# A change to a kernel

A Trainium2 kernel in Tile. Each change is traced through the code before it is run; then its result is given, and at the end why.

## The inputs

From the reference program:

~~~python
D_MODEL = 1024
BATCH = 1
SEQ = 1024
DEPTH = 2
DEC_BATCH = 8
DEC_SEQ = 8
PAST_LEN = 8192
PAGE_SIZE = 128
GLA_HEADS = 4
GLA_DK = D_MODEL // 2
GLA_DV = D_MODEL
GLA_DK_HEAD = GLA_DK // GLA_HEADS
GLA_DV_HEAD = GLA_DV // GLA_HEADS
GATE_RANK = 16
GATE_TAU = 16.0
GLA_CHUNK = 64
WINDOWS = (128, 512, 2048)
DILATIONS = (1, 4, 16)
N_GROUPS = 3
HEAD_DIM = 64
HEADS_PER_GROUP = D_MODEL // HEAD_DIM
KV_HEADS = 4
Q_PER_KV = HEADS_PER_GROUP // KV_HEADS
Q_BLOCK = 128
N_BUCKETS = 32
MAX_EXACT = 16
MAX_DISTANCE = 2048
D_FF = -(-8 * D_MODEL // (3 * 256)) * 256
EPS = 1e-6
kernel_name = 'yoco_gla_dilated_swa_decode_step'
_drawn_inputs = setup_inputs
def setup_inputs(seed: int = 0) -> dict:
    key = jax.random.key(seed)
    ks = jax.random.split(key, 20)
    n_a = DEPTH // 2
    n_b = DEPTH - n_a
    f32 = jnp.float32
    nrm = lambda k, shp, sc: jax.random.normal(k, shp, f32) * sc
    x_prompt = nrm(ks[0], (BATCH, SEQ, D_MODEL), 1.0)
    x_sample = nrm(ks[1], (DEC_BATCH, DEC_SEQ, D_MODEL), 1.0)
    state_gla = nrm(ks[2], (n_a, DEC_BATCH, GLA_HEADS, GLA_DK_HEAD, GLA_DV_HEAD), 0.5)
    cache_win1 = nrm(ks[3], (DEC_BATCH, min(WINDOWS[0], PAST_LEN), 2, KV_HEADS, HEAD_DIM), 1.0)
    cache_win2 = nrm(ks[4], (DEC_BATCH, min(WINDOWS[1], PAST_LEN), 2, KV_HEADS, HEAD_DIM), 1.0)
    cache_win3 = nrm(ks[5], (DEC_BATCH, min(WINDOWS[2], PAST_LEN), 2, KV_HEADS, HEAD_DIM), 1.0)
    norm_g = 1.0 + nrm(ks[6], (DEPTH, 4, D_MODEL), 0.02)
    w_in_a = nrm(ks[7], (n_a, D_MODEL, 2 * GLA_DK + 2 * GLA_DV + GATE_RANK), D_MODEL ** -0.5)
    w_a2 = nrm(ks[8], (n_a, GATE_RANK, GLA_DK), GATE_RANK ** -0.5)
    b_a = nrm(ks[9], (n_a, GLA_DK), 0.1)
    g_onorm = 1.0 + nrm(ks[10], (n_a, GLA_DV_HEAD), 0.02)
    w_o_a = nrm(ks[11], (n_a, GLA_DV, D_MODEL), GLA_DV ** -0.5)
    g_kv = 1.0 + nrm(ks[12], (D_MODEL,), 0.02)
    w_kv = nrm(ks[13], (D_MODEL, N_GROUPS * 2 * KV_HEADS * HEAD_DIM), D_MODEL ** -0.5)
    w_q_b = nrm(ks[14], (n_b, D_MODEL, N_GROUPS * HEADS_PER_GROUP * HEAD_DIM), D_MODEL ** -0.5)
    w_o_b = nrm(ks[15], (n_b, HEADS_PER_GROUP * HEAD_DIM, D_MODEL), (HEADS_PER_GROUP * HEAD_DIM) ** -0.5)
    rel_bias = nrm(ks[16], (N_BUCKETS, N_GROUPS * HEADS_PER_GROUP), 0.1)
    w_gate_up = nrm(ks[17], (DEPTH, D_MODEL, 2 * D_FF), D_MODEL ** -0.5)
    w_down = nrm(ks[18], (DEPTH, D_FF, D_MODEL), D_FF ** -0.5)
    return {'x_prompt': x_prompt, 'x_sample': x_sample, 'state_gla': state_gla,
            'cache_win1': cache_win1, 'cache_win2': cache_win2, 'cache_win3': cache_win3,
            'norm_g': norm_g, 'w_in_a': w_in_a, 'w_a2': w_a2, 'b_a': b_a, 'g_onorm': g_onorm,
            'w_o_a': w_o_a, 'g_kv': g_kv, 'w_kv': w_kv, 'w_q_b': w_q_b, 'w_o_b': w_o_b,
            'rel_bias': rel_bias, 'w_gate_up': w_gate_up, 'w_down': w_down}
def setup_inputs(seed=0):
    import zlib
    import numpy as np
    out = dict(_drawn_inputs(seed))
    spreads = {}
    factors = {'g_kv': 2.885}
    for name, (base, spread) in spreads.items():
        noise = np.random.default_rng([zlib.crc32(name.encode()), seed]).standard_normal(out[name].shape)
        drawn = base * np.exp(spread * noise) if base else spread * noise
        out[name] = __import__('jax').numpy.asarray(drawn.astype(out[name].dtype))
    for name, factor in factors.items():
        out[name] = (out[name] * factor).astype(out[name].dtype)
    return out
~~~

## The kernel

This version passes the check below. Parts that the changes do not touch are left out, as marked.

~~~python
from contextlib import ExitStack
import concourse.bass as bass
import concourse.tile as tile
from concourse import mybir
from concourse._compat import with_exitstack
F32 = mybir.dt.float32
F32R = mybir.dt.float32r
U8 = mybir.dt.uint8
AF = mybir.ActivationFunctionType
ALU = mybir.AluOpType
P = 128
D = 1024
KD = 8
SEQ = 1024
NB = 8
NS = 8
TOK = SEQ + NB * NS
EPS = 1e-6
CH = [(0, 384), (384, 384), (768, 320)]
TT = [[0, 128, 256], [0, 128, 256], [0, 128, 192]]
DFF = 2816
NHC = DFF // P
QSCALE = 128 ** -0.5
LEVELS = [64, 32, 16, 8, 4, 2, 1]
DIL = [1, 4, 16]
WIN = [128, 512, 2048]
NEG = -1e30
ORDER = [2, 1, 0]
LEAD = 10
EARLY = 4
MRATE = 0.65
ML = 0.65
AHEAD = 1
LATE = 1
FIRST = 5
OUTAT = 0
SUMS = 4
ORD = 1
BQ = "sync"
BO = "sync"
BT = 0
BD = 0
LASTSQ = 0
FTAG = ["aux"] * 3 + ["mm"] * 3
NEWY = 1
TICK = 4
FF = (2, 0)
SMC = 15
OSQ = (0, 0, 0)
HIF = 0
CPF = 0
GATES = 1
BANKS = dict(gq=["mm"], qk=["aux"], kpp=["nrm"], pp=["nrm", "mx"], po=["mx"], sa=["aux"], spp=["aux"], spo=["aux"], mpo=["aux"])
CLASSES = [1, 4, 8]
class Weights:
    def __init__(self, k, ahead=2):
        self.k, self.ahead = k, ahead
        self.plan, self.made, self.at = [], [], 0
    def add(self, src, shape, gain=None, cols=None):
        self.plan.append((src, shape, gain, cols))
        return len(self.plan) - 1
    def _make(self):
        k, nc = self.k, self.k.nc
        src, (a, b), gain, cols = self.plan[len(self.made)]
        n = len(self.made)
        st = k.base.tile([P, D], F32, name=f"ws{n}", tag="ws", bufs=k.nws)
        h = k.base.tile([P, D], F32R, name=f"wh{n}", tag="wh", bufs=k.nw)
        l = k.base.tile([P, D], F32R, name=f"wl{n}", tag="wl", bufs=k.nw)
        v = [t[:, :a * b].rearrange("p (a b) -> p a b", b=b) for t in (st, h, l)]
        w = b if cols is None else cols
        with k.tc.high_priority() if n > FIRST else ExitStack():
# ... lines 72 to 76 left out
            if cols is not None:
                zero = k.zeros.to_broadcast([P, a, b - w])
                nc.vector.tensor_copy(v[1][:, :, w:], zero)
                nc.vector.tensor_copy(v[2][:, :, w:], zero)
# ... lines 81 to 83 left out
            else:
                for i in range(a):
                    g = gain(i)
                    nc.scalar.activation(v[1][:, i], v[0][:, i], AF.Copy, scale=g)
                    nc.vector.scalar_tensor_tensor(
                        out=v[2][:, i], in0=v[0][:, i], scalar=g, in1=v[1][:, i].bitcast(F32),
                        op0=ALU.mult, op1=ALU.subtract)
        self.made.append((v[1], v[2]))
    def get(self, n):
        while len(self.made) <= min(n + self.ahead, len(self.plan) - 1):
            self._make()
        return self.made[n]
class Kern:
    def __init__(self, ctx, tc, ins, outs, dbg):
        self.ctx, self.tc, self.nc = ctx, tc, tc.nc
        self.i, self.o, self.dbg = ins, outs, dbg
        self.nws, self.nw = 2, 8
        self.three, self.free, self.turn = True, False, 0
        self.pace = None
        self.n = 0
    def nm(self, s):
        self.n += 1
        return f"{s}_{self.n}"
    def ps(self, tag):
        if tag == "mm" and self.three:
            self.turn = (self.turn + 1) % 3
            tag = "mx" if self.turn == 2 else "mm"
        if tag in BANKS:
            ring = BANKS[tag]
            self.turn += 1
            tag = ring[self.turn % len(ring)]
        return self.psum.tile([P, 512], F32, name=self.nm(tag), tag=tag, bufs={"mm": 2, "mx": 1, "aux": 4, "nrm": 1}[tag])
    def U(self, c, dt=F32R):
        n = CH[c][1]
        t = "U" if n == 384 else "U2"
        return self.base.tile([P, n], dt, name=self.nm("u"), tag=t, bufs=32 if n == 384 else 16)
    def Y(self, c, full=False):
        n = 384 if full else CH[c][1]
        t = "Y" if n == 384 else "Y2"
        return self.pool.tile([P, n], F32, name=self.nm("y"), tag=t, bufs=self.bufs[t])
    def T(self, dt=F32):
        return self.pool.tile([P, 384], dt, name=self.nm("t"), tag="T", bufs=self.bufs["T"])
    def H(self, dt=F32):
        return self.pool.tile([P, 384], dt, name=self.nm("h"), tag="H", bufs=self.bufs["H"])
    def small(self, w=4):
        return self.base.tile([P, 8], F32, name=self.nm("s"), tag="small", bufs=9)[:, :w]
    def mmc(self, chain, *args, **kw):
        m = self.nc.tensor.matmul(*args, **kw)
        if chain:
            self.after(m, chain[-1])
        chain.append(m.ins.name)
    def after(self, m, name):
        self.tc.add_manual_dep(
            m.ins, name, mybir.DependencyInfo(mybir.DependencyClass.NoSync, mybir.DependencyReason.DATA), reason="order")
    def mm3(self, out, w, x, start, stop):
        mm = self.nc.tensor.matmul
        m = mm(out, lhsT=w[0], rhs=x[0], start=start, stop=False)
        if self.pace and start is not None:
            self.after(m, self.pace)
        mm(out, lhsT=w[0], rhs=x[1], start=False, stop=False)
        mm(out, lhsT=w[1], rhs=x[0], start=False, stop=stop)
    def gemm(self, *args, **kw):
        for _ in self.gemm_steps(*args, **kw):
            pass
    def gemm_steps(self, ps, unit, u, c, n0, n=P, kk=None):
        nt = CH[c][1]
        w = self.W.get(unit)
        for k in range(KD):
            self.mm3(ps[:, :nt], (w[0][:, k, n0:n0 + n], w[1][:, k, n0:n0 + n]),
                     (u[k][c][0][:, :nt], u[k][c][1][:, :nt]), k == 0, k == KD - 1)
            yield
    def squares(self, sqs, src, n, k, own=None):
        nc = self.nc
        t = own or self.T()
        nc.scalar.activation(t[:, :n], src, AF.Square)
        if k % SUMS:
            nc.vector.tensor_add(sqs[-1][:, :n], sqs[-1][:, :n], t[:, :n])
        else:
            sqs.append(t)
    def rstd_col(self, acc, c, width, p):
        nc = self.nc
        accs = acc if isinstance(acc, list) else [acc]
        for x, a in enumerate(accs):
            for j, t0 in enumerate(TT[c]):
                nc.tensor.matmul(p[:, 384 + j:385 + j], lhsT=a[:, t0:t0 + P], rhs=self.ones,
                                 start=x == 0 and j == 0, stop=x == len(accs) - 1 and j == 2)
        ms, r = self.small(3), self.small(3)
        nc.vector.tensor_scalar(ms, p[:, 384:387], 1.0 / width, EPS, ALU.mult, ALU.add)
        nc.gpsimd.tensor_tensor(out=r, in0=ms, in1=self.mhalf[:, :3], op=ALU.pow)
        return r
    def rstd(self, acc, c, width):
        p = self.ps("nrm")
        r = self.rstd_col(acc, c, width, p)
        for j, t0 in enumerate(TT[c]):
            self.nc.tensor.transpose(p[:, t0:t0 + P], r[:, j:j + 1].to_broadcast([P, P]), self.ident)
        return p
    def split_u(self, src, c):
        nc, n = self.nc, CH[c][1]
        h, l = self.U(c), self.U(c)
        nc.scalar.activation(h, src[:, :n], AF.Copy)
        nc.vector.tensor_sub(l, src[:, :n], h.bitcast(F32))
        return h, l
    def prenorm(self, u, hs, acc, c, g, rb=None):
        nc, n = self.nc, CH[c][1]
        rb = rb or self.rstd(acc, c, D)
        for k in range(KD):
            t = self.T()
            if g is None:
                nc.vector.tensor_mul(t[:, :n], hs[k][:, :n], rb[:, :n])
            else:
                nc.vector.scalar_tensor_tensor(
                    out=t[:, :n], in0=hs[k][:, :n], scalar=self.gain(g, k), in1=rb[:, :n],
                    op0=ALU.mult, op1=ALU.mult)
            u[k][c] = self.split_u(t, c)
    def gain(self, row, k):
        return self.gains[:, row * KD + k:row * KD + k + 1]
    def residual(self, c, own=False):
        hs = []
        for k in range(KD):
            t = self.H()[:, :CH[c][1]] if own else self.U(c, F32)
            self.nc.sync.dma_start(out=t, in_=self.hT[c][k])
            hs.append(t)
        return hs
    def postnorm(self, ys, acc, c, g, hs, keep):
        nc, n = self.nc, CH[c][1]
        rb = self.rstd(acc, c, D)
        sq = []
        for k in range(KD):
            x = y = ys[k][:, :n]
            if not keep and c < 2 and NEWY:
                ys[k] = self.Y(c)
                y = ys[k][:, :n]
            nc.vector.scalar_tensor_tensor(out=y, in0=x, scalar=self.gain(g, k), in1=rb[:, :n], op0=ALU.mult, op1=ALU.mult)
            add = nc.vector if k in (1, 3, 5, 7) else nc.gpsimd
            add.tensor_add(y, y, hs[k])
            self.squares(sq, y, n, k)
            if keep:
                nc.sync.dma_start(out=self.hT[c][k], in_=y)
        return sq
    def setup(self):
        nc, tc, ctx = self.nc, self.tc, self.ctx
        self.base = ctx.enter_context(tc.tile_pool(name="base", bufs=1))
        self.psum = ctx.enter_context(tc.tile_pool(name="psum", bufs=1, space=bass.MemoryType.PSUM))
        b = self.base
        self.ident = b.tile([P, P], F32, name="ident")
        nc.sync.dma_start(out=self.ident, in_=self.i["c_ident"])
        self.mask8 = b.tile([P, NB], F32, name="mask8")
        self.ones = b.tile([P, 1], F32, name="ones")
        nc.vector.memset(self.ones, 1.0)
        self.mhalf = b.tile([P, 4], F32, name="mhalf")
        nc.vector.memset(self.mhalf, -0.5)
        self.zeros = b.tile([P, 1, 1], F32, name="zeros")
        nc.vector.memset(self.zeros, 0.0)
        self.hT = [[tc.dram_tile([P, n], F32, name=f"hT{c}_{k}") for k in range(KD)] for c, (_, n) in enumerate(CH)]
        self.oT = [[tc.dram_tile([P, n], F32, name=f"oT{c}_{k}") for k in range(KD)] for c, (_, n) in enumerate(CH)]
        self.bT = [[tc.dram_tile([P, n], F32, name=f"bT{h}_{c}") for c, (_, n) in enumerate(CH)] for h in range(4)]
        self.bs = []
        self.rT = [[tc.dram_tile([P, n], F32, name=f"rT{c}_{k}") for k in range(KD)] for c, (_, n) in enumerate(CH)]
        dt = tc.dram_tile
        self.hr = [[dt([P, D], F32, name=f"hr{c}_{j}") for j in range(3)] for c in range(3)]
        self.kvs = [dt([SEQ, 512], F32, name=f"kvs{g}") for g in range(3)]
        self.kvn = [dt([NB * NS, 512], F32, name=f"kvn{g}") for g in range(3)]
        self.ext = [dt([16, 384], F32, name=f"ext{g}") for g in range(6)]
        self.og = [[dt([2, P, SEQ], F32, name=f"og{g}_{c}") for c in range(4)] for g in range(3)]
        self.sts = [[dt([SEQ, 8], F32, name=f"sts{g}_{c}") for c in range(4)] for g in range(3)]
        self.qs = [[dt([4, 64, 64], F32, name=f"qs{g}_{c}") for c in range(4)] for g in range(3)]
        self.os = [dt([P, NB * P], F32, name=f"os{g}") for g in range(3)]
        self.sml = b.tile([P, 3, 2, NB], F32, name="sml")
        self.gains = b.tile([P, 78], F32, name="gains")
        self.W = Weights(self)
        self.shifts = self.cache_shifts()
        W, i = self.W, self.i
        def col(src, n0, n=P):
            return W.add(src[:, n0:n0 + n].rearrange("(k p) n -> p k n", p=P), (KD, P), cols=None if n == P else n)
        def col4(src, k0, n0, gain=None):
            return W.add(src[k0 * P:(k0 + 4) * P, n0:n0 + 256].rearrange("(k p) n -> p k n", p=P), (4, 256), gain)
        def col2(src, k0, n0, gain=None):
            return W.add(src[k0 * P:(k0 + 2) * P, n0:n0 + 512].rearrange("(k p) n -> p k n", p=P), (2, 512), gain)
        def row(src, k):
            return W.add(src[k * P:(k + 1) * P, :].rearrange("p (a n) -> p a n", a=1), (1, D))
        w_in = i["w_in_a"][0]
        self.u_a = col(w_in, 3072, 16)
        self.u_q, self.u_k, self.u_v = [0] * 4, [0] * 4, [0] * 4
        for h in range(4):
            self.u_q[h] = col(w_in, h * P)
            self.u_k[h] = col(w_in, 512 + h * P)
            self.u_v[h] = [col4(w_in, k0, 1024 + h * 256) for k0 in (0, 4)]
        self.u_r = [col(w_in, 2048 + m * P) for m in range(8)]
        self.u_g, self.u_u, self.u_d = [0, 0], [0, 0], [0, 0]
        self.ffn_units(0, col, row)
        gkv = lambda k0: (lambda j: self.gain(8, k0 + j))
        gq = lambda k0: (lambda j: self.gain(4, k0 + j))
        self.u_kv = [[col2(i["w_kv"], k0, g * 512, gkv(k0)) for k0 in (0, 2, 4, 6)] for g in range(3)]
        self.u_cq = {}
        for g in ORDER:
# ... lines 279 to 282 left out
    def ffn_units(self, l, col, row):
        i = self.i
        if l == 0:
            self.u_o = [col(i["w_o_a"][0], m * P) for m in range(8)]
        gu, dn = i["w_gate_up"][l], i["w_down"][l]
        self.u_g[l], self.u_u[l], self.u_d[l] = [0] * NHC, [0] * NHC, [0] * NHC
        for m in range(NHC // 2):
            for c in (2 * m, 2 * m + 1):
                self.u_g[l][c] = col(gu, c * P)
                self.u_u[l][c] = col(gu, DFF + c * P)
            for c in (2 * m, 2 * m + 1):
                self.u_d[l][c] = row(dn, c)
    def params(self):
        nc = self.nc
        st = self.H()
        nc.scalar.dma_start(out=st[0:64, :P], in_=self.i["norm_g"].rearrange("l f (k p) -> (l f k) p", p=P))
        nc.scalar.dma_start(out=st[64:72, :P], in_=self.i["g_kv"].rearrange("(k p) -> k p", p=P))
        nc.scalar.dma_start(out=st[72:76, :P], in_=self.i["b_a"].rearrange("o (k p) -> (o k) p", p=P))
        nc.scalar.dma_start(out=st[76:78, :P], in_=self.i["g_onorm"].rearrange("o (k p) -> (o k) p", p=P))
        pt = self.ps("aux")
        nc.tensor.transpose(pt[:, :78], st[0:78, :P], self.ident[0:78, 0:78])
        nc.scalar.activation(self.gains, pt[:, :78], AF.Copy)
    def params2(self):
        nc = self.nc
        self.lmask = self.pool.tile([P, 6, P], U8, name="lmask")
        for x in range(2):
            lm = self.H()
            nc.scalar.dma_start(out=lm, in_=self.i["c_lmask"][:, x * 384:(x + 1) * 384])
            nc.vector.tensor_copy(self.lmask[:, 3 * x:3 * x + 3].rearrange("p l i -> p (l i)"), lm)
        self.wa2 = [self.H(), self.H()]
        for c in range(3):
            for e in range(2):
                nc.scalar.dma_start(out=self.wa2[e][32 * c:32 * c + 16, :256], in_=self.i["w_a2"][0][:, e * 256:(e + 1) * 256])
        nc.sync.dma_start(out=self.mask8, in_=self.i["c_mask8"])
    def bias_rows(self):
        nc = self.nc
        rb = self.H()
        nc.scalar.dma_start(out=rb[0:32, :48], in_=self.i["rel_bias"])
        nc.vector.memset(rb[32:33, :48], NEG)
        ohs = []
        for x in range(6):
            ohs.append(self.H())
            getattr(nc, BQ).dma_start(out=ohs[x][0:33], in_=self.i["c_onehot"][x])
        for x in range(6):
            g, oh = x % 3, ohs[x]
            pb = self.ps("aux")
            nc.tensor.matmul(pb[0:16, :384], lhsT=rb[0:33, g * 16:(g + 1) * 16], rhs=oh[0:33], start=True, stop=True)
            t = self.T() if BT else self.H()
            if BD:
# ... lines 332 to 335 left out
    def cache_shifts(self):
        res = []
        for g, parts in ((2, 8), (1, 2), (0, 1)):
            n = (WIN[g] - NS) // parts
            for b in range(NB):
                to = self.o[7 + g][b].rearrange("w k c d -> w (k c d)")
                src = self.i[f"cache_win{g + 1}"][b].rearrange("w k c d -> w (k c d)")
                res += [(to[x * n:(x + 1) * n], src[NS + x * n:NS + (x + 1) * n]) for x in range(parts)]
        return res
    def load_x(self, c):
        nc, t0 = self.nc, CH[c][0]
        xs, parts = [], []
        for j in range(3):
            if c == 2 and j == 2:
                src, r = self.i["x_sample"].rearrange("b s d -> (b s) d"), 64
            else:
                src, r = self.i["x_prompt"][0, t0 + j * P:t0 + (j + 1) * P], P
            views = []
            if c == 0:
                row = self.wslot("wl" if (j + c) % 2 else "wh")
                nc.sync.dma_start(out=row, in_=src)
            for x, n0 in enumerate(range(0, D, 384)):
                w = min(384, D - n0)
                if c == 0:
# ... lines 360 to 367 left out
    def x_norm(self, c, parts):
        nc = self.nc
        sums = self.base.tile([P, 9], F32, name=self.nm("xq"))
        for r, w, v, x in parts:
            nc.scalar.activation(self.T()[0:r, :w], v, AF.Square, accum_out=sums[0:r, x:x + 1])
        ms, r = self.small(3), self.small(3)
        if c == 2:
            nc.vector.memset(sums[64:128, 6:9], 1.0)
        nc.vector.tensor_reduce(out=ms, in_=sums.rearrange("p (j x) -> p j x", x=3), op=ALU.add, axis=mybir.AxisListType.X)
        nc.vector.tensor_scalar(ms, ms, 1.0 / D, EPS, ALU.mult, ALU.add)
        nc.gpsimd.tensor_tensor(out=r, in0=ms, in1=self.mhalf[:, :3], op=ALU.pow)
        return r
    def turn_x(self, c, xs):
# ... lines 381 to 384 left out
        for k in range(KD):
            pt = self.ps("aux")
            for j in range(3):
                m = 64 if (c == 2 and j == 2) else P
                nc.tensor.transpose(pt[:, j * P:j * P + m], xs[j][k], self.ident[0:m, 0:m])
            h = self.Y(c)
            nc.vector.tensor_copy(h[:, :n], pt[:, :n])
            nc.sync.dma_start(out=self.hT[c][k], in_=h[:, :n])
            hs.append(h)
        p = self.ps("nrm")
        for j in range(3):
            m = 64 if (c == 2 and j == 2) else P
            nc.tensor.transpose(p[:, j * P:j * P + m], r[0:m, j:j + 1].to_broadcast([m, P]), self.ident[0:m, 0:m])
        return hs, p
    def evac(self, ps, c, scale=None):
        nc, n = self.nc, CH[c][1]
        t = self.Y(c)
        with self.tc.high_priority():
            nc.scalar.activation(t[:, :n], ps[:, :n], AF.Copy, scale=1.0 if scale is None else scale)
        return t
    def proj_v(self, u, h, c, vs):
        nc, n = self.nc, CH[c][1]
        vs += [self.Y(c, full=True) for _ in range(2)]
        wv = [self.W.get(x) for x in self.u_v[h]]
        for j, t0 in enumerate(TT[c]):
            ps = self.ps("mm")
            for k in range(KD):
                w = wv[k // 4]
                self.mm3(ps[:, :256], (u[k][c][0][:, t0:t0 + P], u[k][c][1][:, t0:t0 + P]),
                         (w[0][:, k % 4], w[1][:, k % 4]), k == 0, k == KD - 1)
                yield
# ... lines 416 to 418 left out
    def gates(self, h, cs):
        nc = self.nc
        tm = []
        for c in cs:
            n = CH[c][1]
            pz = self.ps("aux")
            nc.tensor.matmul(pz[:, :n], lhsT=self.wa2[h // 2][32 * c:32 * c + 16, h % 2 * P:(h % 2 + 1) * P],
                             rhs=self.aT[32 * c:32 * c + 16, :n], start=True, stop=True)
            t, m = self.T(), self.T()
            ba = self.gains[:, 72 + h:73 + h]
            nc.scalar.activation(t[:, :n], pz[:, :n], AF.Abs, bias=ba)
            nc.vector.tensor_scalar(m[:, :n], pz[:, :n], ba, 0.0, ALU.add, ALU.min)
            x = nc.scalar.activation(t[:, :n], t[:, :n], AF.Exp, scale=-1.0)
            tm.append((t, m))
        last = x.ins.name
        for c, (t, m) in zip(cs, tm):
# ... lines 435 to 440 left out
            for s0, w in segs:
                nc.vector.tensor_tensor_scan(out=b[:, s0:s0 + w], data0=m[:, s0:s0 + w], data1=t[:, s0:s0 + w],
                                             initial=0.0, op0=ALU.add, op1=ALU.subtract)
            if h:
                nc.sync.dma_start(out=self.bT[h][c], in_=b[:, :n])
            else:
                self.bs.append(b)
    def gate(self, h, c):
        if h == 0:
            return self.bs[c]
        b = self.Y(c)
        self.nc.sync.dma_start(out=b[:, :CH[c][1]], in_=self.bT[h][c])
        return b
    def gla(self, h, c, q, k, b, vs, S, more, side, rate):
# ... lines 455 to 457 left out
        nt = npr // P
        mm = nc.tensor.matmul
        att = self.H()
        av = att[:, :npr].rearrange("p (j i) -> p j i", i=P)
        s0, s1 = 256, 320
        def prods(a, bq, small):
            pl = self.ps("aux")
            for j in range(nt):
                mm(pl[:, j * P:(j + 1) * P], lhsT=a[:, j * P:(j + 1) * P], rhs=bq[:, j * P:(j + 1) * P], start=True, stop=True)
            if sample and small:
                mm(pl[:, s0:s1], lhsT=a[:, 192:320], rhs=bq[:, s0:s1], start=True, stop=True)
            return pl
        pl = prods(k, q, True)
        nc.vector.tensor_mul(av, pl[:, :npr].rearrange("p (j i) -> p j i", i=P),
                             self.ident.unsqueeze(1).to_broadcast([P, nt, P]))
        if sample:
            nc.vector.tensor_mul(att[64:128, s0:s1], pl[64:128, s0:s1], self.ident[64:128, 64:128])
        for li, s in enumerate(LEVELS):
            if li == OUTAT:
                self.gla_out()
            w = n if (sample and s <= 4) else npr
            f = self.T()
            def vw(t):
                return t[:, :w].rearrange("p (g e s) -> p g e s", e=2, s=s)
            fv, bv, qv, kv = vw(f), vw(b), vw(q), vw(k)
            ng = w // (2 * s)
            ref = bv[:, :, 0, s - 1:s].to_broadcast([P, ng, s])
            nc.vector.tensor_sub(fv[:, :, 0, :], ref, bv[:, :, 0, :])
            nc.vector.tensor_sub(fv[:, :, 1, :], bv[:, :, 1, :], ref)
            nc.scalar.activation(f[:, :w], f[:, :w], AF.Exp, scale=1.0 / 16)
            nc.vector.tensor_mul(fv[:, :, 0, :], fv[:, :, 0, :], kv[:, :, 0, :])
            nc.vector.tensor_mul(fv[:, :, 1, :], fv[:, :, 1, :], qv[:, :, 1, :])
# ... lines 490 to 495 left out
            else:
                pl = prods(f, f, s <= 4)
                msk = self.lmask[:, li - 1]
                nc.vector.copy_predicated(av, msk.unsqueeze(1).to_broadcast([P, nt, P]),
                                          pl[:, :npr].rearrange("p (j i) -> p j i", i=P))
                if sample and s <= 4:
                    nc.vector.copy_predicated(att[64:128, s0:s1], msk[64:128, 64:128], pl[64:128, s0:s1])
        qt, kt = self.H(), self.H()
        nc.scalar.activation(qt[:, :n], b[:, :n], AF.Exp, scale=1.0 / 16)
        eb = self.small(8)
        nc.vector.tensor_copy(eb[:, :nt], qt[:, :npr].rearrange("p (j i) -> p j i", i=P)[:, :, P - 1])
        last = b[:, :npr].rearrange("p (j i) -> p j i", i=P)[:, :, P - 1:P]
        nc.vector.tensor_sub(kt[:, :npr].rearrange("p (j i) -> p j i", i=P), last.to_broadcast([P, nt, P]),
                             b[:, :npr].rearrange("p (j i) -> p j i", i=P))
        if sample:
            ebs = self.small(8)
            nc.vector.tensor_copy(ebs, qt[:, s0:s1].rearrange("p (j i) -> p j i", i=NS)[:, :, NS - 1])
            lasts = b[:, s0:s1].rearrange("p (j i) -> p j i", i=NS)[:, :, NS - 1:NS]
            nc.vector.tensor_sub(kt[:, s0:s1].rearrange("p (j i) -> p j i", i=NS), lasts.to_broadcast([P, NB, NS]),
                                 b[:, s0:s1].rearrange("p (j i) -> p j i", i=NS))
        nc.scalar.activation(kt[:, :n], kt[:, :n], AF.Exp, scale=1.0 / 16)
        nc.vector.tensor_mul(qt[:, :n], qt[:, :n], q[:, :n])
        nc.vector.tensor_mul(kt[:, :n], kt[:, :n], k[:, :n])
        pk = self.ps("aux")
        for j, t0 in enumerate(TT[c]):
            nc.tensor.transpose(pk[:, j * P:(j + 1) * P], kt[:, t0:t0 + P], self.ident)
        ktT = self.H()
        nc.scalar.activation(ktT[:, :384], pk[:, :384], AF.Copy)
        for x in more:
            self.gates(*x)
        po = [self.ps("aux") for _ in range(2)]
        ch = [[], []]
        for j in range(nt):
            sl = slice(j * P, (j + 1) * P)
            for f in range(2):
                fs = slice(f * P, (f + 1) * P)
                self.mmc(ch[f], po[f][:, sl], lhsT=vs[f][:, sl], rhs=att[:, sl], start=True, stop=S is None)
                if S is not None:
                    self.mmc(ch[f], po[f][:, sl], lhsT=S[:, fs], rhs=qt[:, sl], start=False, stop=True)
            pS = self.ps("aux")
            for f in range(2):
                mm(pS[:, f * P:(f + 1) * P], lhsT=ktT[:, sl], rhs=vs[f][:, sl], start=True, stop=True)
            Sn = self.H()[:, :256]
            if S is None:
                nc.vector.tensor_copy(Sn, pS[:, :256])
            else:
                nc.vector.scalar_tensor_tensor(out=Sn, in0=S, scalar=eb[:, j:j + 1], in1=pS[:, :256],
                                               op0=ALU.mult, op1=ALU.add)
            S = Sn
        if sample:
            nc.sync.dma_start(out=self.o[2][0, 0, h], in_=S)
            for bb in range(NB):
                Sb = self.H()
                nc.scalar.dma_start(out=Sb[:, :256], in_=self.i["state_gla"][0, bb, h])
                for f in range(2):
                    self.mmc(ch[f], po[f][:, s0 + bb * NS:s0 + (bb + 1) * NS], lhsT=Sb[:, f * P:(f + 1) * P],
                       rhs=qt[:, s0 + bb * NS:s0 + (bb + 1) * NS], start=bb == 0, stop=False)
                km = self.T()
                nc.vector.tensor_scalar(km[64:128, :P], ktT[64:128, 256:384], self.mask8[64:128, bb:bb + 1], None, ALU.mult)
                pS = self.ps("aux")
                for f in range(2):
                    mm(pS[:, f * P:(f + 1) * P], lhsT=km[64:128, :P], rhs=vs[f][64:128, 256:384], start=True, stop=True)
                nc.vector.scalar_tensor_tensor(out=Sb[:, :256], in0=Sb[:, :256], scalar=ebs[:, bb:bb + 1], in1=pS[:, :256],
                                               op0=ALU.mult, op1=ALU.add)
                nc.scalar.dma_start(out=self.o[6][0, bb, h], in_=Sb[:, :256])
                for _ in range(rate):
                    next(side, None)
            for f in range(2):
                self.mmc(ch[f], po[f][:, s0:s1], lhsT=vs[f][64:128, 256:384], rhs=att[64:128, s0:s1], start=False, stop=True)
        og, sq = [], []
        for f in range(2):
            o = self.OT()
            nc.scalar.activation(o[:, :n], po[f][:, :n], AF.Copy)
            sq.append(self.T())
            nc.scalar.activation(sq[f][:, :n], o[:, :n], AF.Square)
            og.append(o)
        nc.vector.tensor_add(sq[0][:, :n], sq[0][:, :n], sq[1][:, :n])
        p = self.ps("nrm")
        self.normed = (h, c, og, p, self.rstd_col(sq[0], c, 256, p))
        return S
    def OT(self):
        return self.H()
    def gla_out(self):
        if self.normed is None:
            return
        nc = self.nc
        (h, c, og, p, r), self.normed = self.normed, None
        n = CH[c][1]
        for j, t0 in enumerate(TT[c]):
            nc.tensor.transpose(p[:, t0:t0 + P], r[:, j:j + 1].to_broadcast([P, P]), self.ident)
        for f in range(2):
            o = og[f]
            nc.vector.scalar_tensor_tensor(out=o[:, :n], in0=o[:, :n], scalar=self.gains[:, 76 + f:77 + f],
                                           in1=p[:, :n], op0=ALU.mult, op1=ALU.mult)
            nc.sync.dma_start(out=self.oT[c][2 * h + f], in_=o[:, :n])
    def proj_a(self, u, c):
        n = CH[c][1]
        ps = self.ps("mm")
        self.gemm(ps, self.u_a, u, c, 0)
        self.nc.scalar.activation(self.aT[32 * c:32 * c + 16, :n], ps[0:16, :n], AF.Copy)
    def proj_qkv(self, u, h, c, made):
        ps, vs = self.ps("mm"), []
        yield from self.gemm_steps(ps, self.u_q[h], u, c, 0)
        q = self.evac(ps, c, QSCALE)
        ps = self.ps("mm")
        yield from self.gemm_steps(ps, self.u_k[h], u, c, 0)
        k = self.evac(ps, c)
        yield from self.proj_v(u, h, c, vs)
        made.append((q, k, vs))
    def proj_r(self, u, c):
        for m in range(8):
            ps = self.ps("mm")
            yield from self.gemm_steps(ps, self.u_r[m], u, c, 0)
            t = self.evac(ps, c)
            self.nc.sync.dma_start(out=self.rT[c][m], in_=t[:, :CH[c][1]])
    def layer0(self):
        u = [[None] * 3 for _ in range(KD)]
        xs = [self.load_x(0)]
        self.params()
        self.W.get(self.u_a)
        self.aT, self.normed = self.H(), None
        steps = [(h, c) for h in range(4) for c in range(3)]
        made = []
        for c in range(4):
            if c < 3:
                hs, acc = self.turn_x(c, xs[c])
                if c == 0:
                    self.params2()
                if c < 2:
                    xs.append(self.load_x(c + 1))
                self.prenorm(u, hs, None, c, 0, acc)
            if c:
                self.proj_a(u, c - 1)
                for _ in self.proj_qkv(u, 0, c - 1, made):
                    pass
        S = None
        for s, (h, c) in enumerate(steps):
# ... lines 633 to 642 left out
            if c == GATES and h < 3:
                more.append((h + 1, range(3)))
            if s + 3 < len(steps):
                side = self.proj_qkv(u, *steps[s + 3], made)
            else:
                side = self.proj_r(u, c)
            S = self.gla(h, c, q, k, b, vs, S if c else None, more, side, 5 if s < 11 else 8)
# ... lines 650 to 652 left out
    def out_prep(self, *args, **kw):
        u = [[None] * 3 for _ in range(KD)]
        for _ in self.prep_steps(u, *args, **kw):
            pass
        return u
    def prep_steps(self, u, l, c, k0=0, so=None):
        nc, n = self.nc, CH[c][1]
        for k in range(k0, KD):
            if l == 0 or so:
                t = self.T()
            else:
# ... lines 664 to 666 left out
            if so:
                nc.sync.dma_start(out=t[:, :256], in_=self.oT[c][k][:, :256])
                nc.gpsimd.tensor_copy(t[:, 256:320], so[k // 4][:, k % 4 * 64:(k % 4 + 1) * 64])
            else:
                nc.sync.dma_start(out=t[:, :n], in_=self.oT[c][k])
# ... lines 672 to 701 left out
    def op_part(self, ps, u, c, x, m, xu=None):
        n = CH[c][1]
        w = self.W.get(self.u_op[x][m // 2])
        ms = slice(m % 2 * P, (m % 2 + 1) * P)
        for k in range(EARLY):
            x0, x1 = u[k][c]
            self.mm3(ps[:, :n], (w[0][:, k, ms], w[1][:, k, ms]), (x0[:, :n], x1[:, :n]),
                     k == 0 and xu != 1, k == EARLY - 1 and xu != 0)
            yield
    def out_late(self):
        self.W.ahead = LATE
        for c in range(2):
            while self.merged < 3 * (c + 1):
                yield
            if len(self.us) == c:
                self.us.append(self.out_prep(1, c, EARLY))
                yield
            if c == 0:
                for m in range(8):
                    yield from self.op_late(0, m)
    def op_late(self, c, m):
        ps = self.ps("gq")
        yield from self.op_part(ps, self.us[c][EARLY:], c, 1, m)
        y = self.part[c][m]
        with self.tc.high_priority():
            self.nc.vector.tensor_add(y, y, ps[:, :CH[c][1]])
    def out_square(self, ys, acc, c, m):
        nc, n = self.nc, CH[c][1]
        if OSQ[c] and len(acc) < 2:
            acc.append(self.H())
            t = acc[-1]
# ... lines 733 to 735 left out
        else:
            t = self.T()
        nc.scalar.activation(t[:, :n], ys[m][:, :n], AF.Square)
        a = acc[m % len(acc)]
        if t is not a:
            eng = nc.gpsimd if m % 2 and len(acc) > 1 and OSQ[c] == 2 else nc.vector
            eng.tensor_add(a[:, :n], a[:, :n], t[:, :n])
    def out_gemm(self, l, u, c, side=iter(())):
        ys, acc = [], []
# ... lines 745 to 758 left out
    def out_norm(self, ys, acc, u2, c, g_post, g_pre, rows):
        nc = self.nc
        hs = self.residual(c, not rows and c < 2)
        acc = self.postnorm(ys, acc, c, g_post, hs, not rows)
        self.prenorm(u2, ys, acc, c, g_pre)
        if rows:
            self.side.append(self.out_rows(ys, c))
    def out_rows(self, ys, c):
        nc = self.nc
        for j, t0 in enumerate(TT[c]):
            for k0 in range(0, KD, 3):
                w = min(3, KD - k0) * P
                pt = self.ps("nrm")
                for k in range(k0, k0 + w // P):
                    nc.tensor.transpose(pt[:, (k - k0) * P:(k - k0 + 1) * P], ys[k][:, t0:t0 + P], self.ident)
                t = self.T()
                if k0 == 3:
# ... lines 776 to 780 left out
    def tick(self, n):
        while n and self.side:
            n -= 1
            self.ticked += 1
            next(self.side[0])
            if self.ticked % 9 == 0:
                self.side.pop(0)
# ... lines 788 to 814 left out
    def gate_up(self, l, u, m, c):
# ... lines 816 to 820 left out
        t = self.pool.tile([P, 384], F32, name=self.nm("g"), tag="G", bufs=1)
# ... lines 822 to 842 left out
    def ffn(self, l, u, late, finish):
# ... lines 844 to 847 left out
        def flush(keep):
            while len(todo) > keep:
                p, c = todo.pop(0)
                if p == 0 and self.side:
                    self.tick(9 * (c + 1) - self.ticked)
                self.down(l, hid, p, c, ys)
        def gu(p, c):
            for m in (2 * p, 2 * p + 1):
                hid[m][c] = self.gate_up(l, u, m, c)
                self.tick(TICK)
# ... lines 858 to 882 left out
    def finish_norm(self, c, ys, g_post, u2, g_pre):
        nc, n = self.nc, CH[c][1]
        acc = []
        for k in range(KD):
            self.squares(acc, ys[k][:, :n], n, k)
        hs = self.residual(c)
        acc = self.postnorm(ys, acc, c, g_post, hs, True)
        self.prenorm(u2, ys, acc, c, g_pre)
    def kv_group(self, u, g, cs):
        nc = self.nc
        for c in cs:
            for j, t0 in enumerate(TT[c]):
                smp = c == 2 and j == 2
                ps = self.ps("mm")
                for k in range(KD):
                    w = self.W.get(self.u_kv[g][k // 2])
                    self.mm3(ps, (u[k][c][0][:, t0:t0 + P], u[k][c][1][:, t0:t0 + P]),
                             (w[0][:, k % 2], w[1][:, k % 2]), k == 0, k == KD - 1)
                tok = CH[c][0] + t0
                r = slice(64, 128) if smp else slice(0, P)
                for e in range(2):
# ... lines 904 to 918 left out
        if 2 in cs:
            nc.gpsimd.dma_start(out=self.o[7 + g][:, WIN[g] - NS:].rearrange("b i k c d -> b i (k c d)"),
                                in_=self.kvn[g].rearrange("(b i) n -> b i n", i=NS))
    def tl(self, tag, shape, dt=F32):
        return self.pool.tile(shape, dt, name=self.nm(tag), tag=tag, bufs=self.bufs[tag])
    def proj_cq(self, u, c, g, q):
        nc = self.nc
        wq = [self.W.get(x) for x in self.u_cq[c, g]]
        def tile(i):
            while len(q) <= i:
                q.append(self.tl("Q", [P, SEQ]) if g == 2 else self.tl("Q", [P, 2, 512], F32R))
            return q[i]
        for ch, (t0, n) in enumerate(CH):
            n1 = min(n, SEQ - t0)
            for j in range(2):
                ps = self.ps("gq")
# ... lines 935 to 940 left out
                with self.tc.high_priority():
                    if g == 2:
                        nc.scalar.activation(tile(j).rearrange("p (r m) -> p r m", r=8)[:, :, t0 // 8:(t0 + n1) // 8],
                                             ps[:, :n1].rearrange("p (m r) -> p r m", r=8), AF.Copy, scale=0.125)
                    else:
                        for h in range(2):
                            a, b = max(t0, h * 512), min(t0 + n1, h * 512 + 512)
                            if a >= b:
                                continue
                            r = 4 if g else 1
                            t = tile(2 * h + j).rearrange("p e (r m) -> p e r m", r=r)
                            pv = ps[:, a - t0:b - t0].rearrange("p (m r) -> p r m", r=r)
                            o = slice((a - h * 512) // r, (b - h * 512) // r)
                            for e in range(2):
                                hi, lo = slice(e * 64, e * 64 + 64), slice(64 - e * 64, 128 - e * 64)
                                nc.scalar.activation(t[hi, e, :, o], pv[hi], AF.Copy, scale=0.125)
                                nc.vector.scalar_tensor_tensor(
                                    out=t[lo, e, :, o], in0=pv[hi], scalar=0.125, in1=t[hi, e, :, o].bitcast(F32),
                                    op0=ALU.mult, op1=ALU.subtract)
                    if n1 < n:
                        qn = self.tl("qn", [P, NB * NS])
                        nc.scalar.activation(qn, ps[:, n1:n], AF.Copy, scale=0.125)
                if n1 < n:
                    nc.sync.dma_start(out=self.qs[g][c][2 * j:2 * j + 2].rearrange("e d t -> (e d) t"), in_=qn)
    def attend_load(self, c, g):
# ... lines 966 to 969 left out
        for hq in range(4):
            t = self.tl("bias", [P, 256])
            nc.sync.dma_start(out=t[:, :w], in_=bass.AP(tensor=ext.tensor, offset=ext.offset + (4 * c + hq) * 384,
                                                        ap=[[1, P], [1, w]]))
            bias.append(t)
        yield bias
        for hf in range(2):
            raw = self.tl("K", [P, 4, 3, 64])
            for x, off in enumerate((0, 0, 256)):
                t = raw[:, :, x]
                src = self.kvs[g][:, off + c * 64:off + (c + 1) * 64]
# ... lines 981 to 993 left out
            for t in range(4):
                nc.tensor.transpose(pt[:, t * P:(t + 1) * P], raw[:, t, 0:2].rearrange("p e d -> p (e d)"), self.ident)
            if g == 2:
                kT = self.tl("KT", [P, 512])
# ... lines 998 to 1003 left out
    def attend(self, c, g, q, load):
        nc = self.nc
        mm = nc.tensor.matmul
        bias = next(load)
        kv = [next(load)]
        late = None
        order = (0, 2, 4, 6, 1, 3, 5, 7) if g == 1 else range(8)
        rs = self.tl("rs", [P, 8, 8]) if g else None
        for i, t in enumerate(order):
            if i == 1:
                kv.append(next(load))
# ... lines 1015 to 1051 left out
            for hq in range(4):
                pv = ps[hq % 2][:, (hq // 2) * 256:(hq // 2) * 256 + w]
                s = self.tl("S", [P, 256])
                nc.vector.tensor_tensor_reduce(s[:, :w], pv, bias[hq][:, :w][:, ::-1], -1.0, 1e38,
                                               ALU.add, ALU.min, row[:, hq:hq + 1])
                nc.scalar.activation(s[:, :w], s[:, :w], AF.Exp, bias=row[:, hq:hq + 1], scale=-1.0,
                                     accum_out=row[:, 4 + hq:5 + hq])
                pr.append(s)
# ... lines 1060 to 1069 left out
    def attend_out(self, c, g, nk, pr, v, out, dst):
        nc = self.nc
        mm = nc.tensor.matmul
        pT = []
        for kt in range(nk):
            pp = self.ps("pp")
            for x, hq in enumerate((0, 2, 1, 3)):
                m = nc.tensor.transpose(pp[:, x * P:(x + 1) * P], pr[hq][:, kt * P:(kt + 1) * P], self.ident)
            h, l = self.tl("PT", [P, 512], F32R), self.tl("PT", [P, 512], F32R)
            nc.scalar.activation(h, pp, AF.Copy)
# ... lines 1080 to 1096 left out
        if g:
            nc.sync.dma_start(out=self.og[g][c].rearrange("e p (t n) -> p e t n", t=8)[:, :, dst], in_=out)
        yield m.ins.name
        if g == 0:
            self.ready[c] += 1
    def merge(self, c):
        nc = self.nc
        for h in range(2):
# ... lines 1105 to 1107 left out
            for e in range(2):
                a = self.wslot("wh")
                o1, o2 = a[:, :512], a[:, 512:]
                nc.sync.dma_start(out=o1, in_=self.og[1][c][e, :, h * 512:(h + 1) * 512])
                nc.sync.dma_start(out=o2.rearrange("p (t m) -> p t m", t=8),
                                  in_=self.og[2][c][e].rearrange("p (t m) -> p t m", t=8)[:, :, h * 64:(h + 1) * 64])
                ov.append((o1, o2))
            while self.ready[c] < 4 * h + 4:
# ... lines 1116 to 1134 left out
            for x in range(2):
                nc.vector.tensor_copy(rows[x], self.zeros.to_broadcast([P, 2, 72]))
                for g in range(3):
                    hi, lo = [rows[x][:, :, 32 * g + y:32 * g + y + 4] for y in (0, 4)]
# ... lines 1139 to 1142 left out
            for i in range(4):
                nc.tensor.transpose(pt[0:72, i * P:(i + 1) * P], rows[i // 2][:, i % 2], self.ident)
            th = [self.tl("row", [P, 256], F32R) for _ in range(2)]
            for x in range(2):
                nc.scalar.activation(th[x][0:72], pt[0:72, x * 256:x * 256 + 256], AF.Copy)
            yield
            for e in range(2):
                oe, (o1, o2) = o[:, e], ov[e]
                for g, t, r in ((1, o1, 4), (2, o2, 8), (0, oe, 1)):
                    pb = self.ps("mpo")
                    rows8 = slice(32 * g, 32 * g + 8)
                    for x in range(2):
                        nc.tensor.matmul(pb[:, x * 256:x * 256 + 256], lhsT=sel[rows8, e * P:e * P + P], rhs=th[x][rows8],
                                         start=True, stop=True)
                    if g:
# ... lines 1158 to 1160 left out
                    yield
                add = nc.vector if c == 3 and h else nc.gpsimd
                for t, r in ((o1, 4), (o2, 8)):
                    ev = oe.rearrange("p (m r) -> p m r", r=r)
                    add.tensor_add(ev, ev, t.rearrange("p (r m) -> p m r", r=r))
                for ch, x0, x1 in (((0, 0, 384), (1, 384, 512)) if h == 0 else ((1, 0, 256), (2, 256, 512))):
                    y0 = 512 * h + x0 - CH[ch][0]
# ... lines 1168 to 1171 left out
    def spread_setup(self):
        nc = self.nc
        sel = self.tl("sel", [P, 256], F32R)
        i = self.ident[0:72]
        s = self.tl("S", [P, 256])
        for g in range(3):
# ... lines 1178 to 1188 left out
    def wslot(self, tag, dt=F32):
        return self.base.tile([P, D], dt, name=self.nm("x"), tag=tag, bufs=self.nw)
# ... lines 1191 to 1229 left out
        def fetch(kv):
            cw = self.i[f"cache_win{g + 1}"][b, :, kv].rearrange("(m r) c d -> m r (c d)", r=step)
            res = []
            for x in range(0, n, 4):
                w = min(4, n - x)
                t = self.wslot(tags[x // 4])
                nc.sync.dma_start(out=t[:, :w * 256].rearrange("m (r n) -> m r n", r=w), in_=cw[:, x:x + w])
                res.append(t)
            return res
        def cls(ts, r, p):
            return ts[r // 4][:, (r % 4) * 256 + p * P:(r % 4) * 256 + (p + 1) * P]
        def cols(t, r):
            if g == 0:
                return t
            if g == 2:
                return t[:, r * 8:(r + 1) * 8]
            return t.rearrange("k (e r x) -> k r e x", e=2, r=4)[:, r]
        def half(t, p):
            return t[:, p * 64:(p + 1) * 64]
# ... lines 1249 to 1286 left out
        ps = self.ps("sa")
# ... lines 1288 to 1364 left out
        acc = []
# ... lines 1366 to 1368 left out
        r = self.rstd_col(acc, c, D, self.ps("nrm"))
        for j, t0 in enumerate(TT[c]):
# ... lines 1371 to 1385 left out
        def samples(smp, g, bs, tags=("wh", "wl")):
            gens = [self.sample(g, b, *smp, tags) for b in bs]
            next(gens[0])
            for x, e in enumerate(gens):
                for y, _ in enumerate(e):
                    if y == 3 and x + 1 < len(gens):
                        next(gens[x + 1])
                    yield
            self.sampling -= 1
            if not self.sampling:
                self.W.ahead = AHEAD
        def advance(last=False):
            for e in list(side):
                e[2] += e[1]
                while e[2] >= 1 or last:
                    e[2] -= 1
                    if next(e[0], self) is self:
                        side.remove(e)
                        break
        def early():
            while merged[0] < EARLY // 2:
                yield
            yield from self.out_early()
            yield from self.out_late()
        def merging(c):
            while merged[0] < c:
                yield
            yield from self.merge(c)
            merged[0] += 1
# ... lines 1415 to 1460 left out
    def run(self):
# ... lines 1462 to 1464 left out
        with tc.tile_pool(name="p1", bufs=1) as self.pool:
# ... lines 1466 to 1480 left out
        with tc.tile_pool(name="p3", bufs=1) as self.pool:
# ... lines 1482 to 1485 left out
        with tc.tile_pool(name="p4", bufs=1) as self.pool:
# ... lines 1487 to 1491 left out
NAMES = ["x_prompt", "x_sample", "state_gla", "cache_win1", "cache_win2", "cache_win3", "norm_g", "w_in_a", "w_a2",
# ... lines 1493 to 1516 left out
def yoco_step_kernel(ctx, tc, ins, outs, dbg=None):
    k = Kern(ctx, tc, ins, outs, dbg)
    k.run()
    return k
_OUTS = [((1, 1024, 1024), "float32"), ((8, 8, 1024), "float32"), ((1, 1, 4, 128, 256), "float32"),
# ... lines 1522 to 1524 left out
def kernel(**inputs):
# ... lines 1526 to 1534 left out
    for name, a in host.items():
        arrays[f"in_{name}_dram"] = a
        ins[name] = nc.dram_tensor(f"in_{name}_dram", a.shape, _mybir.dt.from_np(a.dtype), kind="ExternalInput").ap()
    for i, (shape, dtype) in enumerate(_OUTS):
        dt = _mybir.dt.from_np(_np.dtype(dtype))
        outs.append(nc.dram_tensor(f"out_{i}_dram", shape, dt, kind="ExternalOutput").ap())
# ... lines 1541 to 1545 left out
~~~

## The check

Each version is built for the chip and then run in the instruction-level simulator with its race detector on. The run must end, and the outputs must be finite and agree with the reference within bounds. A version can fail by a data race, a semaphore race, a deadlock, NaN or inf, wrong values, a read of memory that it has not written, or a refusal by the build. The simulator fills memory that was never written with NaN and refuses most reads of bytes that still belong to an earlier tile. Tile gives a tile its slot at its first write; tiles of one tag take their slots in the order in which the code first writes them, while other ready work may be reordered; a deadlock over slots is found when the kernel is built.

## Change 1, to the kernel above

~~~diff
--- before.py
+++ after.py
@@ -171,11 +171,13 @@
         nc.vector.tensor_scalar(ms, p[:, 384:387], 1.0 / width, EPS, ALU.mult, ALU.add)
         nc.gpsimd.tensor_tensor(out=r, in0=ms, in1=self.mhalf[:, :3], op=ALU.pow)
         return r
-    def rstd(self, acc, c, width):
+    def rstd(self, acc, c):
+        nc, n = self.nc, CH[c][1]
         p = self.ps("nrm")
-        r = self.rstd_col(acc, c, width, p)
-        for j, t0 in enumerate(TT[c]):
-            self.nc.tensor.transpose(p[:, t0:t0 + P], r[:, j:j + 1].to_broadcast([P, P]), self.ident)
+        accs = acc if isinstance(acc, list) else [acc]
+        for x, a in enumerate(accs):
+            nc.tensor.matmul(p[:, :n], lhsT=self.mean.to_broadcast([P, P]), rhs=a[:, :n], start=x == 0, stop=x == len(accs) - 1)
+        nc.vector.tensor_scalar(p[:, :n], p[:, :n], EPS, None, ALU.add)
         return p
     def split_u(self, src, c):
         nc, n = self.nc, CH[c][1]
@@ -185,7 +187,7 @@
         return h, l
     def prenorm(self, u, hs, acc, c, g, rb=None):
         nc, n = self.nc, CH[c][1]
-        rb = rb or self.rstd(acc, c, D)
+        rb = rb or self.rstd(acc, c)
         for k in range(KD):
             t = self.T()
             if g is None:
@@ -206,7 +208,7 @@
         return hs
     def postnorm(self, ys, acc, c, g, hs, keep):
         nc, n = self.nc, CH[c][1]
-        rb = self.rstd(acc, c, D)
+        rb = self.rstd(acc, c)
         sq = []
         for k in range(KD):
             x = y = ys[k][:, :n]
@@ -228,8 +230,10 @@
         self.ident = b.tile([P, P], F32, name="ident")
         nc.sync.dma_start(out=self.ident, in_=self.i["c_ident"])
         self.mask8 = b.tile([P, NB], F32, name="mask8")
-        self.ones = b.tile([P, 1], F32, name="ones")
+        ones = b.tile([P, 2], F32, name="ones")
+        self.ones, self.mean = ones[:, 0:1], ones[:, 1:2]
         nc.vector.memset(self.ones, 1.0)
+        nc.vector.memset(self.mean, 1.0 / D)
         self.mhalf = b.tile([P, 4], F32, name="mhalf")
         nc.vector.memset(self.mhalf, -0.5)
         self.zeros = b.tile([P, 1, 1], F32, name="zeros")
@@ -567,11 +571,10 @@
             o = self.OT()
             nc.scalar.activation(o[:, :n], po[f][:, :n], AF.Copy)
             sq.append(self.T())
-            nc.scalar.activation(sq[f][:, :n], o[:, :n], AF.Square)
+            nc.scalar.activation(sq[f][:, :n], o[:, :n], AF.Square, scale=(D / 256) ** 0.5)
             og.append(o)
         nc.vector.tensor_add(sq[0][:, :n], sq[0][:, :n], sq[1][:, :n])
-        p = self.ps("nrm")
-        self.normed = (h, c, og, p, self.rstd_col(sq[0], c, 256, p))
+        self.normed = (h, c, og, self.rstd(sq[0], c))
         return S
     def OT(self):
         return self.H()
@@ -579,10 +582,8 @@
         if self.normed is None:
             return
         nc = self.nc
-        (h, c, og, p, r), self.normed = self.normed, None
+        (h, c, og, p), self.normed = self.normed, None
         n = CH[c][1]
-        for j, t0 in enumerate(TT[c]):
-            nc.tensor.transpose(p[:, t0:t0 + P], r[:, j:j + 1].to_broadcast([P, P]), self.ident)
         for f in range(2):
             o = og[f]
             nc.vector.scalar_tensor_tensor(out=o[:, :n], in0=o[:, :n], scalar=self.gains[:, 76 + f:77 + f],
~~~

### Trace

1. The diff, hunk by hunk.
 - `rstd`: drops the `width` argument, `rstd_col` and three transposes. It adds a matmul per accumulator into `p[:, :n]` of the "nrm" bank and one in-place `tensor_scalar`.
 - `prenorm` and `postnorm`: the calls become `self.rstd(acc, c)`.
 - `setup`: the "ones" tile grows from [P, 1] to [P, 2]; `self.ones` and `self.mean` are its columns.
 - End of `gla`: Square gets `scale=(D / 256) ** 0.5`, and `rstd` replaces `ps("nrm")` plus `rstd_col`; the tuple has four members.
 - `gla_out`: unpacks four members; the transposes are gone.

2. Operands of the new matmul. `lhsT=self.mean.to_broadcast([P, P])` is 128 partitions by 128 columns of step 0, F32 in SBUF. `rhs=a[:, :n]` is F32 with n = 384, 384 or 320, under the 512 columns of one bank. The output has 128 partitions × n F32. The removed transposes took a [P, P] broadcast of a column as an operand too, and that form remains in `turn_x`. Both `mean` and `ones` are written by `nc.vector.memset` before use, to different columns. `squares` writes `t[:, :n]` in full before the read. Operands close.

3. Accumulation flags. With `SUMS = 4` and eight k values, `squares` appends at k = 0 and k = 4, so `accs` has two entries where `squares` made the list. Trip 0 is start=True, stop=False; trip 1 is start=False, stop=True. From `gla` a single tile `sq[0]` gives start=True, stop=True. The group owns its bank, because "nrm" has one buffer and no other matmul writes that tile now. The first write clears the written-bits and the second adds. This closes.

4. Is the in-place add on PSUM legal, and is it ordered? `tensor_scalar(p[:, :n], p[:, :n], EPS, None, ALU.add)` runs on VectorE, reads one PSUM tensor and writes F32. The Trainium skill's PSUM page allows VectorE one PSUM tensor input and 4-byte writes. Tile tracks the write after the matmul and the consumers after the add, so the bank is not shared in time by two engines. The None second scalar has the form of the `km` instruction in `gla`. This closes.

5. Does the "nrm" ring of one slot deadlock? The old `gla` took the bank at its end and held it until `gla_out` in the next call at `li == OUTAT`, 0. The new code takes it at the same place and its last reader is still `gla_out`. In `prenorm` and `postnorm` the last reader is the k = 7 multiply, and `postnorm` finishes those before the following `prenorm` asks for a bank. The removed `small` tiles and GpSimd pow only lessen the waits. No cycle follows from the printed lines.

6. Scaling of the head norm. Square computes (2·o)² = 4·o²; two tiles are added; the matmul multiplies by 1/1024 and sums 128 partitions. The result is Σo²/256, as before with width 256. For the model width, Σ·1/1024 is the same mean. This closes.

7. What does `rstd` hand back? The old path was mean + EPS in `ms`, then `nc.gpsimd.tensor_tensor(out=r, in0=ms, in1=self.mhalf[:, :3], op=ALU.pow)`, which raised it to -0.5, then a transpose of r. The new path ends at `ALU.add` with EPS, and `return p`. Is the power taken later? `prenorm` uses `tensor_mul(t, hs, rb)` or `op0=ALU.mult, op1=ALU.mult`; `postnorm` uses mult, mult; `gla_out` uses mult, mult. None of them raises to -0.5 or divides. So each norm multiplies by the mean square m where it should multiply by m^-0.5. A row of rms ρ leaves with rms about ρ³ instead of 1.

8. Is the damage finite? The first `prenorm` gets its `rb` from `turn_x`, built from `x_norm` with the pow kept, so q, k, v are sane. With unit-rms x and weights of scale D^-0.5, q·k has variance about 1 after `QSCALE`. Each step's decay is about exp(-0.05) from the 1/16 exponent, so roughly ten past tokens add up: m for o is near 10 on long rows, with spread among 1024 tokens.
 - `gla_out`: o has rms near 3.2 and becomes near 31.
 - Through the left-out gating and `w_o_a` the size is taken as 18, with a gate of rms 0.6; the gate's lines are not printed.
 - `postnorm`: mean square near 340, so y becomes near 6e3, added to a residual of about 1.
 - `prenorm`: mean square near 3.6e7, so u becomes near 2e11.

9. The feed-forward block and its norm. `gate_up` is partly left out. A gated product of two such projections is near 1e22 and `squares` in `finish_norm` would square it to about 1e44, past F32's 3.4e38. Taking the block as only linear, ys stays near 2e11, `postnorm` in `finish_norm` makes it near 8e33, and its own `squares` yields about 6e67. Either reading overflows to inf.

10. How the inf travels. The matmul with an all-1/1024 stationary operand gives a non-finite value in every partition of that token's column. `rb` is then non-finite, and `prenorm` forms non-finite values in t. `split_u` takes h from it and `l = src - h`, which is NaN. The keys and values are matmuls on that u, and their cache outputs carry the NaN. Short rows such as token 0 may stay finite, but one bad token is enough.

11. Remaining places. The four-member `self.normed` is set and unpacked consistently. `rstd_col` keeps its other caller with `self.ones`, still [P, 1]. Callers of `rstd` in left-out lines cannot be checked.

12. Weighing. The new accesses, the in-place PSUM add the riskiest, close by step 4. The missing power -0.5 is met on every schedule. It alone would give wrong values, yet repeated cubing carries the numbers out of F32 range within the first layer, so non-finite values are the forecast first failure, with merely wrong finite values the second candidate.

Verdict before the run: it produces NaN or inf (chance of passing: 2 in 100).

### Result

The version produced NaN or inf.

~~~text
NonfiniteError: dt.float32@y_1225_7293_set:[[384, 128], [1, 384]]_acted has 46834 nonfinite elements, 95.28401692708334%
~~~

## Trying a fix

Step 7 found it: `rstd` returns mean plus EPS without the power -0.5. The message counts 46834 non-finite elements in a 384-wide `y` tile, 95.28 percent of 128 × 384, matching the growth of step 8. A repair can raise `p` to -0.5 inside `rstd`, covering all callers.

~~~diff
--- before.py
+++ after.py
@@ -178,5 +178,8 @@
         for x, a in enumerate(accs):
             nc.tensor.matmul(p[:, :n], lhsT=self.mean.to_broadcast([P, P]), rhs=a[:, :n], start=x == 0, stop=x == len(accs) - 1)
-        nc.vector.tensor_scalar(p[:, :n], p[:, :n], EPS, None, ALU.add)
+        t = self.T()
+        nc.vector.tensor_scalar(t[:, :n], p[:, :n], EPS, None, ALU.add)
+        nc.gpsimd.tensor_tensor(out=t[:, :n], in0=t[:, :n], in1=self.mhalf[:, 0:1].to_broadcast([P, n]), op=ALU.pow)
+        nc.vector.tensor_copy(p[:, :n], t[:, :n])
         return p
     def split_u(self, src, c):
~~~

The power uses the GpSimd form already kept in `rstd_col`, on SBUF because GpSimd cannot reach PSUM, and the copy restores the bank that all callers read. The matmul broadcast stays. The new T tile is first written after the matmuls have read the accumulators, so its wait for a slot should close no cycle. Remaining risks are the width-n broadcast of `mhalf` on GpSimd and left-out users of the T ring; both look small. Chance of passing: 85 in 100.

The patched version passed the check.

The run confirms that the power was the fault and that the added T tile deadlocks nothing; the patched version was not run on a chip. The patch cures the fault and keeps the matmul broadcast. It gives up the add as the last step: a GpSimd power over n columns and a copy back to PSUM follow it. "all callers" reaches beyond the print: printed are `prenorm`, `postnorm` and `gla`; others would be in left-out lines.

## Why change 1 failed

The rule comes from the code: `prenorm`, `postnorm` and `gla_out` only multiply by the tile that `rstd` makes, so it must already hold the power -0.5. Before the change `rstd_col` supplied it with `op=ALU.pow` on `self.mhalf`. A chip would be harmed too, because the missing operation is in the program itself; not run on a chip.

The trace in hindsight. The forecast was right, and step 7 decided it by following `return p` to the multiplies. One number in step 8 is loose: 18² is 324 where it has near 340, which changes nothing that follows. The other recounts hold: (1024 / 256) ** 0.5 is 2, 18³ is about 6e3, (6e3)² is 3.6e7, 6e3 cubed is about 2e11, and 2e11 cubed is 8e33.

Steps 8 and 9 rest on guesses and left-out lines: the decay, the gate rms of 0.6, the size 18 and the form of `gate_up`. The result shows non-finite values, and the patched version, with the power restored, passes. It does not confirm the first site: on both readings step 9 put the overflow in `squares`, which writes a tile from `T` and reads `ys`, while the message names a `y` tile and does not say whether an instruction read or wrote it.

To carry over. When a change replaces a reciprocal-root helper, follow the value it returns to every consumer and check that the power is still applied exactly once. If it is moved to GpSimd, its operands must be in SBUF.
